# A change to a kernel

A Trainium2 kernel in raw Bass. Each change is traced through the code before it is run; then its result is given, and at the end why.

## The inputs

From the reference program:

~~~python
D_MODEL = 1024
BATCH = 1
SEQ = 512
DEPTH = 2
ATTN_HEAD_DIM = 64
ATTN_HEADS = D_MODEL // 128
ATTN_KV_HEADS = ATTN_HEADS // 4
ROPE_DIM = ATTN_HEAD_DIM // 4
ROPE_THETA = 500000.0
WINDOW = 128
ATTN_BLOCK = 128
MLSTM_HEAD_DIM = 128
MLSTM_HEADS = D_MODEL // 256
MLSTM_CHUNK = 64
CONV_WIDTH = 4
N_EXPERTS = 16
N_GROUPS = 4
EXPERTS_PER_GROUP = N_EXPERTS // N_GROUPS
TOP_K = 2
D_FF_EXPERT = D_MODEL // 2
MOE_BLOCK = 256
EPS = 1e-6
ATTN_Q_W = ATTN_HEADS * ATTN_HEAD_DIM
ATTN_KV_W = ATTN_KV_HEADS * ATTN_HEAD_DIM
MLSTM_W = MLSTM_HEADS * MLSTM_HEAD_DIM
IN_WIDTHS = (ATTN_Q_W, ATTN_KV_W, ATTN_KV_W, 2 * MLSTM_W, MLSTM_W, MLSTM_HEADS, MLSTM_HEADS, MLSTM_W, D_MODEL, D_MODEL)
D_IN = ATTN_Q_W + 2 * ATTN_KV_W + 4 * MLSTM_W + 2 * MLSTM_HEADS + 2 * D_MODEL
kernel_name = "hybrid_swa_mlstm_grouped_moe_trunk"
~~~

The reference program's inputs, by name, type and shape:

~~~text
x: float32 [1, 512, 1024]
c: float32 [1, 1024]
positions: int32 [1, 512]
ada_w: float32 [2, 1024, 6144]
ada_b: float32 [2, 6144]
norm_mix_w: float32 [2, 1024]
norm_ffn_w: float32 [2, 1024]
w_in: float32 [2, 1024, 4872]
b_igate: float32 [2, 4]
b_fgate: float32 [2, 4]
q_norm_w: float32 [2, 64]
k_norm_w: float32 [2, 64]
sinks: float32 [2, 8]
conv_w: float32 [2, 4, 1024]
conv_b: float32 [2, 1024]
mlstm_norm_w: float32 [2, 512]
w_attn_up: float32 [2, 512, 1024]
w_mlstm_up: float32 [2, 512, 1024]
w_out: float32 [2, 1024, 1024]
router_w: float32 [1024, 16]
router_bias: float32 [16]
w_gate: float32 [2, 16, 1024, 512]
w_up: float32 [2, 16, 1024, 512]
w_down: float32 [2, 16, 512, 1024]
~~~

## The kernel

This version passes the check below. Parts that the changes do not touch are left out, as marked.

~~~python
from contextlib import ExitStack
import numpy as np
import concourse.bass as bass
from concourse import mybir
ALU = mybir.AluOpType
ACT = mybir.ActivationFunctionType
F32 = mybir.dt.float32
BF16 = mybir.dt.bfloat16
I32 = mybir.dt.int32
U32 = mybir.dt.uint32
AX = mybir.AxisListType
P = 128
# ... lines 13 to 15 left out
MB = 64
# ... lines 17 to 50 left out
def trunk(nc, x, c, positions, ada_w, ada_b, norm_mix_w, norm_ffn_w, w_in, b_igate, b_fgate,
          q_norm_w, k_norm_w, sinks, conv_w, conv_b, mlstm_norm_w, w_attn_up, w_mlstm_up, w_out,
          router_w, router_bias, w_gate, w_up, w_down, out):
    _, S, D = x.shape
    DEPTH = ada_w.shape[0]
    NT = S // P
    KD = D // P
# ... lines 58 to 63 left out
    DM = 128
    E = router_w.shape[1]
# ... lines 66 to 70 left out
    MAXB = (2 * S + E * (MB - 1)) // MB
    ROWS = (MAXB * MB + P - 1) // P * P
# ... lines 73 to 76 left out
    yd = nc.dram_tensor("expert_results", [ROWS, D], F32).ap()
    xlin = nc.dram_tensor("token_rows", [S, D], F32).ap()
    xsave = nc.dram_tensor("x_kept", [S, D], F32).ap()
    with ExitStack() as ctx:
# ... lines 81 to 83 left out
        xs = sb("x_tokens", [P, NT, D])
        regA = sb("regA", [P, NT * D])
        hT = sb("h_features", [P, KD, S])
        regB = sb("regB", [P, 6 * S])
        regP = sb("regP", [P, 2 * 2 * 512])
        regU = sb("regU", [P, 2 * 516])
        vaug = sb("mlstm_v_and_one", [P, NT, HM, DM + 1])
        merged = sb("merged_features", [P, KD, S])
        xn = regA[:, :].rearrange("p (i d) -> p i d", i=NT)
# ... lines 93 to 96 left out
        qkT = regB[:, :].rearrange("p (c t) -> p c t", c=6)
        hmT = regB[:, 0:4 * S].rearrange("p (c t) -> p c t", c=4)
        num = regB[:, 4 * S:4 * S + HM * (DM + 1)].rearrange("p (h n) -> p h n", h=HM)
        pT = regP[:, :].rearrange("p (b k n) -> p b k n", b=2, k=2)
        ke = regP[:, 0:256].rearrange("p (b n) -> p b n", b=2)
        ex = regP[:, 256:512].rearrange("p (b n) -> p b n", b=2)
        wS = regP[:, 512:768].rearrange("p (b n) -> p b n", b=2)
        icb = regP[:, 768:768 + 2 * (DM + 1)].rearrange("p (b n) -> p b n", b=2)
        cst = regP[:, 1028:1028 + HM * (DM + 1)].rearrange("p (h n) -> p h n", h=HM)
        sqs = regP[:, 1544:1544 + 128]
        prm = regP[0:68, 1024:1024 + P]
        prm2 = regP[0:12, 1700:1700 + 2 * P]
        crow = regP[0:KD, 1024 + P:1024 + 2 * P]
        rt = regP[:, 0:1024]
# ... lines 111 to 114 left out
        conv_u = regU[:, :].rearrange("p (b n) -> p b n", b=2)
        tb = regU[:, 0:1024].rearrange("p (b n) -> p b n", b=2)
        gate_parts = regU[:, 519:519 + S]
        mflat = merged[:, :, :].rearrange("p a b -> p (a b)")
        small = mflat[:, 0:D]
        squares = hT[:, 0:2, :].rearrange("p a b -> p (a b)")
        head_squares = mflat[:, 1024:2048]
        xg = [mflat[0:MB, 0:D], mflat[MB:2 * MB, 0:D]]
        xT = mflat[:, 1024:1024 + KD * MB].rearrange("p (k r) -> p k r", k=KD)
        hsil = mflat[:, 1536:2048]
# ... lines 125 to 130 stand in the diff
        vflat = vaug[:, :, :, :].rearrange("p a b c -> p (a b c)")
        as8 = lambda ap: ap.rearrange("p (k n) -> p k n", k=KD)
        gate_w = [as8(ring[:, 1, :]), as8(ring[:, 3, :]), hT[:, :, :]]
        up_w = [as8(ring[:, 0, :]), as8(ring[:, 4, :]), as8(regA[:, :])]
        down_w = [[ring[:, 2, D * k:D * k + D] for k in range(FC)],
                  [regB[:, D * k:D * k + D] for k in range(FC - 1)] + [vflat[:, 0:D]],
                  [ring[:, 5, D * k:D * k + D] for k in range(FC)]]
        head_w = [as8(ring[:, 0, :]), as8(ring[:, 1, :]), as8(ring[:, 2, :]), hT[:, :, :]]
        ada_home = {"x": as8(xs[:, :, :].rearrange("p i d -> p (i d)")), "A": as8(regA[:, :]), 1: as8(ring[:, 1, :])}
        xtile = regP[:, 1024:2048].rearrange("p (k t) -> p k t", k=KD)
        rl_rows = regU[:, 0:P]
        rwa = regU[:, P:P + KD * 32].rearrange("p (k e) -> p k e", k=KD)
        idx = regU[0:MB, P:P + 32].bitcast(I32)
        idx_at = regU[0:MB, P + 32:P + 34].bitcast(I32)
        logit = regU[:, 448:512]
        lbias = regU[:, P + KD * 32:P + KD * 32 + E]
        mrow = regU[:, 0:1024].rearrange("p (b n) -> p b n", b=2)
        def sum_buf(n):
            buf = regU if n < N_HALVED else regP
            return buf[:, 512 * (n % 2):512 * (n % 2) + 512]
        ident = sb("ident", [P, P])
# ... lines 152 to 164 left out
        io64 = sb("iota64", [P, 64])
        pcol = sb("partition_number", [P, 1])
        nhalf = sb("minus_half", [P, 16])
        pc = sb("param_cols", [P, 96])
# ... lines 169 to 173 left out
        g1bc = sb("g1_rows", [P, D])
        g2bc = sb("g2_rows", [P, 512])
# ... lines 176 to 184 left out
        att = sb("att_small", [P, 2, 32])
# ... lines 186 to 190 left out
        in_block = regU[:, 512:768].bitcast(BF16).rearrange("p (j r) -> p j r", j=2 * NT)
        of_block = regU[:, 768:1024].bitcast(BF16).rearrange("p (j b) -> p j b", j=2 * NT)
        slot_u = sb("slot_index", [P, 2, NT], U32)
# ... lines 194 to 200 stand in the diff
        mix_sems, moe_sems = [], []
        def lsem(name):
# ... lines 203 to 205 left out
        def esem(name):
            s = ctx.enter_context(nc.semaphore(name))
            moe_sems.append(s)
            return s
# ... lines 210 to 218 left out
        head_sum, head_row, head_bc, head_read, param_cols, mod_ready = (gsem(n) for n in (
            "head_sum", "head_row", "head_bc", "head_read", "param_cols", "mod_ready"))
# ... lines 221 to 225 left out
        item_in = {n: lsem(f"{n}_in") for n in ("q", "kv", "mqk0", "mqk1", "mv", "mo", "ga0", "ga1", "ya", "yb",
                                                "gb0", "gb1", "wo0", "wo1")}
        x_kept = gsem("x_kept_out")
        ada_in = {at: lsem(f"ada_in_{at}") for at in ada_home}
        ada_summed, ada_total, ada_read = lsem("ada_summed"), lsem("ada_total"), lsem("ada_read")
        xg_in, y_out, idx_step = [gsem("xg_in0"), gsem("xg_in1")], esem("y_out"), esem("idx_step")
# ... lines 232 to 235 left out
        dve_step, pow_ask, pow_done = (lsem(n) for n in ("dve_step", "pow_ask", "pow_done"))
# ... lines 237 to 249 left out
        routed, tables, combined = lsem("routed"), lsem("tables"), esem("combined")
        xt_ready, xt_evac_a, xt_evac_d, gu_ready, sil_ready, hx_ready, ht_ready, ht_evac, y_ready, y_taken = (
# ... lines 252 to 257 stand in the diff
            return ap[bass.ds(l, 1)]
        def cols8(w, l, c0, n):
            return lay(w, l)[:, :, c0:c0 + n].rearrange("a (k p) n -> p (a k) n", p=P)
        SLOT = {"q": 3, "kv": 4, "mqk0": 5, "mqk1": 0, "mv": 1, "mo": 2, "ga0": 3, "ga1": 0, "ya": 1, "yb": 2,
                "gb0": 3, "gb1": 0, "wo0": 4, "wo1": 5}
        COLS = {"q": (AQ, 512), "kv": (AK, 256), "mqk0": (MQK, 512), "mqk1": (MQK + 512, 512), "mv": (MV, 512), "mo": (MO, 512),
# ... lines 264 to 266 left out
        def item(l, name):
# ... lines 268 to 270 left out
            if name in ("wo0", "wo1"):
                r = 512 * int(name[2])
                return slot(name, 4, D), lay(w_out, l)[:, r:r + 512, :].rearrange("a (k p) n -> p (a k) n", p=P)
            return slot(name, 4, D), cols8({"ya": w_attn_up, "yb": w_mlstm_up}[name], l, 0, D)
# ... lines 275 to 281 left out
        def blocks_through(eng, e):
            return eng.value_load(tabs[0:1, bass.ds(e + 32, 1)], min_val=1, max_val=MAXB)
# ... lines 284 to 293 left out
        def wait_reg(eng, sem, value):
            eng.wait_ge(sem, value)
            eng.sem_inc(passed, 1)
# ... lines 297 to 339 left out
        def _(sp):
# ... lines 341 to 359 left out
            with sp.Fori(0, DEPTH) as l:
# ... lines 361 to 366 left out
                sp.dma_start(g2bc[0:64, :], lay(ada_b, l)[:, 5 * D:5 * D + 512].to_broadcast([64, 512])).then_inc(g2_in, 16)
                sp.dma_start(g2bc[64:P, :], lay(ada_b, l)[:, 5 * D + 512:6 * D].to_broadcast([64, 512])).then_inc(g2_in, 16)
                sp.dma_start(xsave.rearrange("(i p) d -> p i d", p=P), xs[:, :, :]).then_inc(x_kept, 16)
# ... lines 370 to 374 left out
                with sp.If(l == 0):
                    sp.wait_ge(zeroed, 2)
                    sp.dma_start(yd.rearrange("(n p) d -> p n d", p=P),
                                 zeros.unsqueeze(1).to_broadcast([P, ROWS // P, D])).then_inc(rows_zeroed, 16)
# ... lines 379 to 404 left out
                def load_down(p, e):
                    if p != 1:
                        sp.dma_start(ring[:, (2, 1, 5)[p], :].rearrange("p (k n) -> p k n", k=FC), of(w_down, l, e)).then_inc(w_dn[p], 16)
                    else:
                        sp.dma_start(regB[:, :].rearrange("p (k n) -> p k n", n=D), of(w_down, l, e)[:, 0:FC - 1, :]).then_inc(w_dn[p], 16)
                        sp.dma_start(down_w[p][FC - 1].unsqueeze(1), of(w_down, l, e)[:, FC - 1:FC, :]).then_inc(w_dn[p], 16)
                def load_expert(p, e):
                    wait_reg(sp, gu_ready, blocks_through(sp, e - BUF))
                    load_gate(p, e)
                    load_up(p, e)
                    wait_reg(sp, y_ready, blocks_through(sp, e - BUF))
# ... lines 416 to 432 left out
                sp.dma_start(xs[:, :, :], xsave.rearrange("(i p) d -> p i d", p=P)).then_inc(x_back, 16)
# ... lines 434 to 445 left out
                sp.wait_ge(xt_ready, 1)
# ... lines 447 to 460 left out
                with sp.If(l < DEPTH - 1):
                    wait_reg(sp, gu_ready, blocks_through(sp, E - 3))
                    load(nxt, "q")
                    load(nxt, "kv")
                    wait_reg(sp, gu_ready, blocks_through(sp, E - 1))
                    wait_reg(sp, y_ready, blocks_through(sp, E - 1))
                with sp.If(l == DEPTH - 1):
                    for i in range(NT):
                        sp.wait_ge(combined, i + 1)
                        sp.dma_start(out[0, P * i:P * i + P, :], xs[:, i, :]).then_inc(out_done, 16)
            sp.wait_ge(out_done, 16 * NT)
        @block.gpsimd
        def _(pool):
            po = nc.gpsimd
# ... lines 475 to 480 left out
            po.memset(wgz[:, :, :], 0.0).then_inc(zeroed, 1)
            pool.wait_ge(zeroed, 1)
            po.memset(cz[:, :, :], 0.0)
            po.memset(zeros, 0.0).then_inc(zeroed, 1)
# ... lines 485 to 492 left out
            po.affine_select(out=mask[:, 0:P], in_=mask[:, 0:P], compare_op=ALU.is_gt, fill=NEG, base=0,
                             pattern=[[1, P]], channel_multiplier=-1)
            po.affine_select(out=mask[:, P:256], in_=mask[:, P:256], compare_op=ALU.is_ge, fill=NEG, base=0,
                             pattern=[[-1, P]], channel_multiplier=1)
            po.affine_select(out=maskT[:, :], in_=maskT[:, :], compare_op=ALU.is_ge, fill=NEG, base=0,
                             pattern=[[1, P]], channel_multiplier=-1)
            po.affine_select(out=triu[:, :], in_=onesb[:, :], compare_op=ALU.is_gt, fill=0.0, base=0,
                             pattern=[[1, P]], channel_multiplier=-1)
            for k in range(8):
                po.memset(thr[:, k:k + 1], float(MB * k) if k else -1.0)
            for g in range(4):
                po.memset(iog[:, g:g + 1], float(g - 8))
            po.iota(pcol[:, :], pattern=[[0, 1]], base=0, channel_multiplier=1, allow_small_or_imprecise_dtypes=True)
            pc_link(po.iota(io64[:, :], pattern=[[1, 64]], base=0, channel_multiplier=0, allow_small_or_imprecise_dtypes=True))
            def power(n, dst, src):
                pool.wait_ge(pow_ask, n)
                w = src.shape[1]
                po.tensor_tensor(dst, src, nhalf[:, 0:w], ALU.pow).then_inc(pow_done, 1)
            def head_power(t):
                for i in range(NT):
                    wait_head(pool, head_sq, t, NT, i + 1)
                    po.tensor_scalar(ss[:, i:i + 1], ss[:, i:i + 1], 1.0 / D, EPS, ALU.mult, ALU.add).then_inc(head_ask, 1)
                    wait_head(pool, head_ask, t, NT, i + 1)
                    po.tensor_tensor(rs[:, i:i + 1], ss[:, i:i + 1], nhalf[:, 0:1], ALU.pow).then_inc(head_pow, 1)
            head_power(0)
            pool.sem_inc(moe_done, 1)
            with pool.Fori(0, DEPTH) as l:
                start_layer(pool, l)
                pool.wait_ge(h1_ready, 2 * NT)
                po.memset(rstack[:, :], 0.0).then_inc(stack_zero, 1)
# ... lines 523 to 526 left out
                for j in range(KD):
                    pool.wait_ge(tb_sum, j + 1)
                    po.tensor_tensor(merged[:, j, :], merged[:, j, :], tb[:, j % 2, :], ALU.add).then_inc(merged_ready, 1)
                for i in range(NT):
                    power(9 + i, rs[:, 4 + i:5 + i], ss[:, 4 + i:5 + i])
                def gather_rows(p, index):
                    po.indirect_dma_start(out=xg[p], out_offset=None, in_=xlin,
                                          in_offset=bass.IndirectOffsetOnAxis(ap=index, axis=0)).then_inc(xg_in[p], 16)
                wait_reg(pool, moe_cleared, l + 1)
                wait_reg(pool, rows_out, l * (16 * NT) + 16 * NT)
                pool.wait_ge(idx_there, 1)
# ... lines 538 to 544 stand in the diff
                    wait_reg(pool, xt_ready, b + 1)
                    with pool.If(b % 2 == 0):
                        po.tensor_copy(idx_at[:, 0:1], idx[:, bass.ds(b + 2, 1)]).then_inc(idx_step, 1)
                        wait_reg(pool, idx_step, b + 1)
                        gather_rows(0, idx_at[:, 0:1])
                    with pool.Else():
# ... lines 551 to 559 stand in the diff
                    head_power(l + 1)
                pool.sem_inc(moe_done, 1)
        @block.scalar
        def _(act):
            ac = nc.scalar
            act.dma_start(xs[:, :, :], x.rearrange("a (i p) d -> p (a i) d", p=P)).then_inc(x_in, 16)
            act.wait_ge(c_cols, 1)
            ac.activation(cz[:, :, 0], ps[2][:, 0:KD], ACT.Silu).then_inc(act_const, 1)
            def square(t, i):
                ac.activation(head_squares, xs[:, i, :], ACT.Square, accum_out=ss[:, i:i + 1]).then_inc(head_sq, 1)
            def normalise(t, i):
                wait_head(act, head_pow, t, NT, i + 1)
                ac.activation(xn[:, i, :], xs[:, i, :], ACT.Copy, scale=rs[:, i:i + 1]).then_inc(head_xn, 1)
            def h1_evac(i):
                act.wait_ge(h1_ready, 2 * i + 1)
                for k in range(4):
                    ins = ac.activation(hT[:, k, P * i:P * i + P], h1_bank(i, 0)[:, P * k:P * k + P], ACT.Identity, scale=A1[:, k:k + 1],
                                        bias=modc[:, k:k + 1])
                ins.then_inc(h1_low, 1)
# ... lines 579 to 590 left out
            normalise(0, NT - 1)
            head_rows(0)
            act.sem_inc(moe_done, 1)
# ... lines 594 to 603 stand in the diff
                    ac.activation(qk_rows[:, i, 0:512], bank[:, :], ACT.Copy)
                    if i >= 1:
                        act.wait_ge(qk_sq, i)
                    ac.activation(small[:, 0:512], bank[:, :], ACT.Square).then_inc(free, 1)
                    if i == 0:
                        h1_evac(2)
                        h1_evac(3)
                    bank, free = ready(act, "kv", i)
# ... lines 612 to 645 left out
                def att_exp(u):
                    n, g = u // HKV, u % HKV
                    lo = 0 if n else P
# ... lines 649 to 734 left out
                for i in range(NT):
# ... lines 736 to 738 left out
                    ac.activation(squares, xs[:, i, :], ACT.Square, accum_out=ss[:, 4 + i:5 + i]).then_inc(ffn_sq, 1)
# ... lines 740 to 744 left out
                    act.dma_start(xlin[P * i:P * i + P, :], xn[:, i, :]).then_inc(rows_out, 16)
                act.wait_ge(z_there, 1)
                ac.activation(rt[:, 0:64], logit, ACT.Exp, scale=-1.0).then_inc(z_there, 1)
# ... lines 748 to 754 stand in the diff
                                             scale=A2[:, k:k + 1], bias=modc[:, 24 + k:25 + k])
                    last.then_inc(xt_evac_a, 1)
                def silu_():
                    ac.activation(hsil[64:P, :], ps[3][0:64, :], ACT.Silu).then_inc(sil_ready, 1)
                def h_evac():
                    ac.activation(hxT[:, :, :].rearrange("p k r -> p (k r)"), ps[4][:, 0:FC * MB], ACT.Copy).then_inc(ht_evac, 1)
                def store_rows(b):
                    wait_reg(act, y_taken, b + 2)
                    for h in range(2):
                        act.dma_start(yd[bass.ds(b * MB, MB), 512 * h:512 * h + 512], yb[64 * h:64 * h + 64, :]).then_inc(y_out, 16)
                act.wait_ge(xt_ready, 1)
                xt_act()
                act.wait_ge(gu_ready, 1)
                silu_()
                act.wait_ge(xt_ready, 2)
# ... lines 770 to 776 stand in the diff
                    xt_act()
# ... lines 778 to 784 stand in the diff
                    for i in range(NT):
                        act.wait_ge(combined, i + 1)
                        square(l + 1, i)
# ... lines 788 to 796 stand in the diff
            te = nc.tensor
            pe.wait_ge(c_in, 16)
            pe.wait_ge(pool_const, 2)
            te.transpose(ps[2][:, 0:KD], crow, ident[0:KD, 0:KD]).then_inc(c_cols, 1)
# ... lines 801 to 808 left out
                    ins = te.matmul(bank[:, q:q + 1], rows[:, P * q:P * q + P], ones[:, 0:1], start=True, stop=True)
                return ins
# ... lines 811 to 818 stand in the diff
                        pe.wait_ge(head_in[j], 16)
                        if j >= 2:
# ... lines 821 to 831 left out
            param_columns(0)
# ... lines 833 to 835 left out
            with pe.Fori(0, DEPTH) as l:
# ... lines 837 to 853 left out
                def h1_transposes(i):
                    wait_reg(pe, head_xn, l * NT + i + 1)
                    if i >= 2:
                        pe.wait_ge(h1_low, i - 1)
                        pe.wait_ge(h1_high, i - 1)
                    for k in range(KD):
                        ins = te.transpose(h1_bank(i, k // 4)[:, P * (k % 4):P * (k % 4) + P], xn[:, i, P * k:P * k + P], ident[:, :])
                        if k % 4 == 3:
                            ins.then_inc(h1_ready, 1)
                def token_group(name, i, w):
                    arrived(pe, name)
                    bank = take(name, i)
                    wv = slot(name, 8, w)
                    for k in range(KD):
                        ins = te.matmul(bank[:, 0:w], hT[:, k, P * i:P * i + P], wv[:, k, :], start=(k == 0), stop=(k == KD - 1))
                    ins.then_inc(pj_ready, 1)
                def feature_group(name, m, rhs, kn, w):
                    part = name if w == D else f"{name}{m // (w // P)}"
# ... lines 872 to 874 left out
                    c0 = P * (m % (w // P))
                    for k in range(kn):
# ... lines 877 to 891 stand in the diff
                    g = k % 4
                    ins = te.matmul(bank[32 * g:32 * g + 32, :], wgz[:, k, :], hT[:, k, :], start=(k < 4), stop=(k >= 4))
                ins.then_inc(pj_ready, 1)
                def qk_transposes(i):
                    pe.wait_ge(qk_ready, i + 1)
                    for name, c0, n in (("qT", 0, 4), ("kT", 4, 2)):
                        bank = take(name, i)
                        for m in range(n):
                            ins = te.transpose(bank[:, P * m:P * m + P], qk_rows[:, i, P * (c0 + m):P * (c0 + m) + P], ident[:, :])
# ... lines 901 to 921 left out
                def att_ptrans(u):
# ... lines 923 to 926 left out
                    for kb in range(0 if n else 1, 2):
                        for h in range(4):
                            ins = te.transpose(att_t[kb][:, P * h:P * h + P], prob[:, u % 2, h, P * kb:P * kb + P], ident[:, :])
# ... lines 930 to 963 left out
                for h in range(HM):
                    bank = take("mubc", h)
                    te.matmul(bank[:, :], ident[0:HM, h:h + 1].to_broadcast([HM, P]), rows4[:, 5, :], start=True, stop=True).then_inc(pj_ready, 1)
# ... lines 967 to 1081 left out
                for j in range(2 * NT):
                    ins = te.matmul(ps[7][0:MB, P:P + 64], in_block[:, j, :], of_block[:, j, :], start=(j == 0), stop=(j == 2 * NT - 1))
                ins.then_inc(idx_sum, 1)
                pe.wait_ge(tables, 1)
                nb = te.value_load(tabs[0:1, 47:48], min_val=E, max_val=MAXB)
                start_experts(pe, l)
                nb1 = te.value_load(tabs[0:1, 48:49], min_val=E - 1, max_val=MAXB - 1)
                rows_before = [te.value_load(tabs[0:1, 50 + p:51 + p], min_val=0, max_val=DEPTH * 16 * (MAXB // 2 + 1)) for p in range(2)]
                def x_transposes(p):
                    for k in range(KD):
                        ins = te.transpose(ps[(2, 6)[k % 2]][:, MB * k:MB * k + MB], xg[p][:, P * k:P * k + P],
                                           ident[MB * p:MB * p + MB, MB * p:MB * p + MB])
                    ins.then_inc(xt_ready, 1)
                def gate_up(p):
# ... lines 1096 to 1099 left out
                    ins.then_inc(gu_ready, 1)
                def h_transposes(b):
                    wait_reg(pe, hx_ready, b + 1)
                    for k in range(FC):
                        ins = te.transpose(ps[4][:, MB * k:MB * k + MB], hx[:, P * k:P * k + P], ident[0:MB, 0:MB])
                    ins.then_inc(ht_ready, 1)
                def down(p):
# ... lines 1107 to 1110 left out
                    ins.then_inc(y_ready, 1)
                def in_buffer(e, products, sems, each, held):
# ... lines 1113 to 1115 left out
                    with pe.If(e % BUF == 0):
                        there(0)
                    with pe.Else():
                        with pe.If(e % BUF == 1):
# ... lines 1120 to 1124 left out
                pe.wait_ge(xt_evac_a, 1)
                pe.wait_ge(xt_evac_d, 1)
                pe.wait_ge(w_gu[0], 32)
# ... lines 1128 to 1133 stand in the diff
                    e0 = te.value_load(tabs[0:1, bass.ds(b, 1)], min_val=0, max_val=E - 1)
                    pe.wait_ge(xt_evac_a, b + 2)
                    pe.wait_ge(xt_evac_d, b + 2)
                    in_buffer(e1, gate_up, w_gu, (32, 32, 32), (0, 0, 0))
                    with pe.If(b % 2 == 0):
# ... lines 1139 to 1141 left out
                        wait_reg(pe, xg_in[1], rows_before[1] + (b // 2) * 16 + 32)
                        x_transposes(1)
                    pe.wait_ge(ht_evac, b + 1)
# ... lines 1145 to 1157 stand in the diff
            ve = nc.vector
            cstep = [0]
# ... lines 1160 to 1164 left out
            clink(ve.tensor_tensor(fold[:, :], ident[:, 0:E], ident[:, 32:32 + E], ALU.add))
            clink(ve.tensor_tensor(fold[:, :], fold[:, :], ident[:, 64:64 + E], ALU.add))
            clink(ve.tensor_tensor(fold[:, :], fold[:, :], ident[:, 96:96 + E], ALU.add))
# ... lines 1168 to 1176 left out
            def hlink(ins):
                hn[0] += 1
                ins.then_inc(head_step, 1)
                dve.wait_ge(head_step, hn[0])
# ... lines 1181 to 1188 stand in the diff
                ve.sem_inc(mod_ready, 1)
            head_cols(0)
            ve.sem_inc(head_read, 1)
            for j in range(HEAD_ADA):
                dve.wait_ge(head_bc, j + 1)
                hlink(ve.tensor_copy(modc[:, 4 * j:4 * j + 4], ps[2 + j % 2][:, 0:4]))
# ... lines 1195 to 1197 left out
            def h1_evac(i):
                dve.wait_ge(h1_ready, 2 * i + 2)
                for k in range(4, KD):
                    ins = ve.tensor_scalar(hT[:, k, P * i:P * i + P], h1_bank(i, 1)[:, P * (k - 4):P * (k - 4) + P], A1[:, k:k + 1], modc[:, k:k + 1],
                                           ALU.mult, ALU.add)
# ... lines 1203 to 1209 stand in the diff
            for f in range(HALF):
                ins = ve.tensor_scalar(rt[:, 64:96].rearrange("p (i f) -> p i f", f=HALF)[:, :, f], rt[:, 4:8], float(inv[f]), None, ALU.mult)
            hlink(ins)
            parts, rest = [], 2.0 * np.pi
            for bits in (8, 8, 8):
                e = np.floor(np.log2(rest)) - (bits - 1)
                parts.append(float(np.floor(rest / 2.0 ** e) * 2.0 ** e))
                rest -= parts[-1]
            parts.append(float(rest))
            BIG = 12582912.0
            hlink(ve.tensor_copy(rt[:, 96:128], rt[:, 64:96]))
            for off, shift, last in ((64, 0.0, 0.0), (96, 0.25, float(np.pi / 2))):
                a, k = rt[:, off:off + 32], rt[:, 128:160]
                hlink(ve.tensor_scalar(k, a, float(1.0 / (2.0 * np.pi)), shift, ALU.mult, ALU.add))
                hlink(ve.tensor_scalar(k, k, BIG, None, ALU.add))
                hlink(ve.tensor_scalar(k, k, -BIG, None, ALU.add))
                for part in parts:
                    hlink(ve.scalar_tensor_tensor(a, k, -part, a, ALU.mult, ALU.add))
# ... lines 1228 to 1233 stand in the diff
                asks = [0]
                def link(ins):
                    n[0] += 1
                    ins.then_inc(dve_step, 1)
                    dve.wait_ge(dve_step, n[0])
# ... lines 1239 to 1242 left out
                def mod_chunk(n):
# ... lines 1244 to 1251 left out
                    elif j in (10, 11):
                        r = 64 * (j - 10)
                        wait_reg(dve, g2_in, l * 32 + 32)
                        link(ve.tensor_tensor(g2bc[r:r + 64, :], bank[r:r + 64, :], g2bc[r:r + 64, :], ALU.add))
# ... lines 1256 to 1258 left out
                    if not ahead and j == 9:
                        link(ve.tensor_tensor(modc[:, 24:40], modc[:, 24:40], pc[:, 80:96], ALU.add))
                        link(ve.scalar_tensor_tensor(A2[:, :], modc[:, 32:40], 1.0, pc[:, 72:80], ALU.add, ALU.mult))
# ... lines 1262 to 1272 left out
                ve.tensor_scalar(wmc[:, :], pc[:, 48:52], 0.5, None, ALU.mult)
                h1_evac(2)
                h1_evac(3)
# ... lines 1276 to 1320 left out
                def att_max(u):
                    nb_, g = u // HKV, u % HKV
                    lo = 0 if nb_ else P
# ... lines 1324 to 1335 left out
                def att_norm(u):
                    nb_ = u // HKV
                    lo = 0 if nb_ else P
# ... lines 1339 to 1415 left out
                def m_state(u):
# ... lines 1417 to 1424 left out
                    kv = ps[6 + u % 2][:, 0:DM + 1]
# ... lines 1426 to 1492 left out
                for i in range(NT):
                    for h in range(2):
# ... lines 1495 to 1497 left out
                        ve.tensor_tensor(xs[:, i, 512 * h:512 * h + 512], xs[:, i, 512 * h:512 * h + 512], regP[:, 0:512], ALU.add).then_inc(x_upd, 1)
# ... lines 1499 to 1558 left out
                link(ve.tensor_scalar(o1, o1, 1.0, None, ALU.is_le))
# ... lines 1560 to 1567 left out
                cmp, nbk, cum, base, cnt = r(532, 128), r(660, 16), r(676, 16), r(692, 16), r(708, 64)
# ... lines 1569 to 1572 left out
                link(ve.tensor_tensor_scan(cum, ones[:, 0:E], nbk, 0.0, ALU.mult, ALU.add))
                link(ve.tensor_tensor(base, cum, nbk, ALU.subtract))
                link(ve.scalar_tensor_tensor(by_token(cnt), base.unsqueeze(1).to_broadcast([P, NT, E]), float(MB), by_token(bank[:, 0:64]),
                                             ALU.mult, ALU.add))
                lo, hi = r(776, 4), r(772, 4)
                link(ve.scalar_tensor_tensor(ms, cnt, 1.0, one, ALU.add, ALU.mult))
                ve.tensor_reduce(hi, by_token(ms), AX.X, ALU.max)
                link(ve.tensor_reduce(lo, by_token(ms), AX.X, ALU.add))
                link(ve.tensor_tensor(lo, lo, hi, ALU.subtract))
                block, row = r(780, 2 * NT), r(788, 2 * NT)
                link(ve.tensor_scalar(block, r(772, 2 * NT), 1.0 / MB, 0.5 / MB - 0.5 - 1.0 / MB, ALU.mult, ALU.add))
                link(ve.tensor_scalar(block, block, BIG, None, ALU.add))
                link(ve.tensor_scalar(block, block, -BIG, None, ALU.add))
                link(ve.scalar_tensor_tensor(row, block, -float(MB), r(772, 2 * NT), ALU.mult, ALU.add))
                ve.scalar_tensor_tensor(in_block, io64[:, :].unsqueeze(1).to_broadcast([P, 2 * NT, 64]), 1.0,
                                        row.unsqueeze(2).to_broadcast([P, 2 * NT, 64]), ALU.add, ALU.is_equal)
                at_block, at_tile = of_block[:, :, 0:32], of_block[:, :, 32:64]
                link(ve.tensor_tensor(at_block, io64[:, 0:32].unsqueeze(1).to_broadcast([P, 2 * NT, 32]),
                                      block.unsqueeze(2).to_broadcast([P, 2 * NT, 32]), ALU.is_equal))
                link(ve.tensor_tensor(at_tile.rearrange("p (k i) b -> p k i b", k=2), at_block.rearrange("p (k i) b -> p k i b", k=2),
                                      io64[:, 0:NT].unsqueeze(1).unsqueeze(3).to_broadcast([P, 2, NT, 32]), ALU.mult))
# ... lines 1594 to 1596 left out
                link(ve.tensor_copy(r(800, 32)[0:MB], ps[7][0:MB, P:P + 32]))
                link(ve.scalar_tensor_tensor(idx[:, :], ps[7][0:MB, P + 32:P + 64], float(P), r(800, 32)[0:MB], ALU.mult, ALU.add))
                ve.sem_inc(idx_there, 1)
                tb32, first = regP[0:1, 1152:1664], regP[0:1, 1664:1696]
                link(ve.tensor_tensor(tb32.rearrange("p (b e) -> p b e", e=E), cum[0:1, :].unsqueeze(1).to_broadcast([1, 32, E]),
                                      io64[0:1, 0:32].unsqueeze(2).to_broadcast([1, 32, E]), ALU.is_le))
# ... lines 1603 to 1608 stand in the diff
                ve.sem_inc(tables, 1)
                half = rows_seen[:, 2:3]
                link(ve.tensor_scalar(half, cum[0:1, E - 1:E], 0.5, -0.25, ALU.mult, ALU.add))
# ... lines 1612 to 1614 left out
                link(ve.tensor_scalar(rows_seen[:, 3:4], cum[0:1, E - 1:E], 16.0, 16.0, ALU.mult, ALU.add))
                link(ve.tensor_tensor(rows_seen[:, 3:4], rows_seen[:, 3:4], half, ALU.subtract))
                for k, at in ((1, hi), (0, lo)):
                    ins = ve.tensor_scalar(slot_u[:, k, :], at, 1.0, None, ALU.subtract)
                link(ins)
                for k, at in enumerate((lo, hi)):
                    link(ve.tensor_tensor(by_token(big), by_token(ms), at.unsqueeze(2).to_broadcast([P, NT, E]), ALU.is_equal))
                    link(ve.tensor_tensor(big, big, s_, ALU.mult))
                    link(ve.tensor_reduce(wsel[:, k, :], by_token(big), AX.X, ALU.add))
                link(ve.tensor_tensor(red, wsel[:, 0, :], wsel[:, 1, :], ALU.add))
                link(ve.reciprocal(red, red))
                link(ve.tensor_tensor(wsel[:, :, :], wsel[:, :, :], red.unsqueeze(1).to_broadcast([P, 2, NT]), ALU.mult))
# ... lines 1627 to 1681 stand in the diff
_INS = ["x", "c", "positions", "ada_w", "ada_b", "norm_mix_w", "norm_ffn_w", "w_in", "b_igate", "b_fgate",
        "q_norm_w", "k_norm_w", "sinks", "conv_w", "conv_b", "mlstm_norm_w", "w_attn_up", "w_mlstm_up",
# ... lines 1684 to 1697 left out
~~~

## The check

Each version is built for the chip and then run in the instruction-level simulator with its race detector on. The run must end, and the outputs must be finite and agree with the reference within bounds. A version can fail by a data race, a semaphore race, a deadlock, NaN or inf, wrong values, a read of memory that it has not written, or a refusal by the build. The simulator fills memory that was never written with NaN and refuses most reads of bytes that still belong to an earlier tile.

## Change 1, to the kernel above

~~~diff
--- before.py
+++ after.py
@@ -125,6 +125,10 @@
         hx = mflat[0:MB, 2048:2560]
         hxT = mflat[:, 2560:2560 + FC * MB].rearrange("p (k r) -> p k r", k=FC)
         yb = mflat[:, 3072:3584]
+        kept = [mflat[:, 3584:4096], yb]
+        picks = regU[:, 256:1024].rearrange("p (i n) -> p i n", i=NT)
+        pick_part = [regP[:, 512 * k:512 * k + 512].rearrange("p (i a r) -> p i a r", i=NT, a=2) for k in range(2)]
+        pickT = [regP[:, 512 * a:512 * a + 512] for a in range(2)]
         rows4 = mflat[0:HM, D:D + 6 * S].rearrange("p (r t) -> p r t", r=6)
         zeros = vaug[:, :, :, :].rearrange("p a b c -> p (a b c)")[:, 0:D]
         yg = [hT[:, :, :].rearrange("p a b -> p (a b)").rearrange("p (i d) -> p i d", i=NT), xn]
@@ -194,7 +198,11 @@
         wsel = sb("gate_weights", [P, 2, NT])
         tabs = sb("block_tables", [1, 64], I32)
         rows_seen = tabs[0:1, 56:60].bitcast(F32)
+        kept_at = att[:, 0, 0:16].rearrange("p (a k i) -> p a k i", a=2, k=2)
+        kept_from = att[:, 0, 16:17]
+        wfar = att[:, 1, 0:8].rearrange("p (k i) -> p k i", k=2)
         ps = [ctx.enter_context(nc.psum_tensor(f"bank{b}", [P, 512], F32)) for b in range(8)]
+        kept_bank = [ps[0:2], ps[2:4], ps[6:8], ps[0:2]]
         pj = ps[0:2]
         att_s = [ps[2], ps[3]]
         att_t = [ps[4], ps[5]]
@@ -252,6 +260,8 @@
             esem(n) for n in ("xt_ready", "xt_evac_a", "xt_evac_d", "gu_ready", "sil_ready", "hx_ready",
                               "ht_ready", "ht_evac", "y_ready", "y_taken"))
         w_gu = [esem(f"w_gate_up{p}") for p in range(BUF)]
+        picks_built, picks_turned, picks_taken, kept_ready, kept_read = (esem(n) for n in (
+            "picks_built", "picks_turned", "picks_taken", "kept_ready", "kept_read"))
         DN = (16, 32, 16)
         out_done, passed = gsem("out_done"), gsem("passed")
         def lay(ap, l):
@@ -538,7 +548,6 @@
                 gather_rows(0, idx[:, 0:1])
                 gather_rows(1, idx[:, 1:2])
                 pool.wait_ge(tables, 1)
-                nb = po.value_load(tabs[0:1, 47:48], min_val=E, max_val=MAXB)
                 nb1 = po.value_load(tabs[0:1, 48:49], min_val=E - 1, max_val=MAXB - 1)
                 start_experts(pool, l)
                 with pool.Fori(0, nb1) as b:
@@ -551,9 +560,10 @@
                         po.tensor_copy(idx_at[:, 1:2], idx[:, bass.ds(b + 2, 1)]).then_inc(idx_step, 1)
                         wait_reg(pool, idx_step, b + 1)
                         gather_rows(1, idx_at[:, 1:2])
-                for k in range(2):
-                    wait_reg(pool, y_out, (nb if k else blocks_through(po, E - 2)) * 32 + 32)
-                    for i in range(NT):
+                nb2 = po.value_load(tabs[0:1, 49:50], min_val=E - 2, max_val=MAXB - 2)
+                wait_reg(pool, y_out, nb2 * 32 + 32)
+                for i in range(NT):
+                    for k in range(2):
                         po.indirect_dma_start(out=yg[k][:, i, :], out_offset=None, in_=yd,
                                               in_offset=bass.IndirectOffsetOnAxis(ap=slot_u[:, k, i:i + 1], axis=0)).then_inc(yg_in[k][i], 16)
                 with pool.If(l < DEPTH - 1):
@@ -594,10 +604,10 @@
             start_layer(act, 0)
             act.wait_ge(mod_ready, 1)
             h1_evac(0)
-            h1_evac(1)
             act.wait_ge(angles, 1)
             ac.activation(sinr[:, :, :].rearrange("p i f -> p (i f)"), rt[:, 64:96], ACT.Sin).then_inc(act_const, 1)
             ac.activation(cosr[:, :, :].rearrange("p i f -> p (i f)"), rt[:, 96:128], ACT.Sin).then_inc(act_const, 1)
+            h1_evac(1)
             with act.Fori(0, DEPTH) as l:
                 for i in range(NT):
                     bank, free = ready(act, "q", i)
@@ -748,7 +758,7 @@
                 act.wait_ge(tables, 1)
                 nb = ac.value_load(tabs[0:1, 47:48], min_val=E, max_val=MAXB)
                 start_experts(act, l)
-                nb1 = ac.value_load(tabs[0:1, 48:49], min_val=E - 1, max_val=MAXB - 1)
+                nb2 = ac.value_load(tabs[0:1, 49:50], min_val=E - 2, max_val=MAXB - 2)
                 def xt_act():
                     for k in range(0, KD, 2):
                         last = ac.activation(xT[:, k, :], ps[2][:, MB * k:MB * k + MB], ACT.Identity,
@@ -770,7 +780,7 @@
                 xt_act()
                 act.wait_ge(ht_ready, 1)
                 h_evac()
-                with act.Fori(0, nb1) as b:
+                with act.Fori(0, nb2) as b:
                     act.wait_ge(gu_ready, b + 2)
                     silu_()
                     act.wait_ge(xt_ready, b + 3)
@@ -778,7 +788,12 @@
                     act.wait_ge(ht_ready, b + 2)
                     h_evac()
                     store_rows(b)
-                store_rows(nb1)
+                act.wait_ge(gu_ready, nb)
+                silu_()
+                act.wait_ge(xt_ready, nb + 1)
+                xt_act()
+                act.wait_ge(ht_ready, nb)
+                h_evac()
                 with act.If(l < DEPTH - 1):
                     start_layer(act, l + 1)
                     wait_reg(act, mod_ready, l + 2)
@@ -788,9 +803,10 @@
                         wait_head(act, head_sq, l + 1, NT, i + 1)
                         if i:
                             normalise(l + 1, i - 1)
-                        if i >= 2:
-                            h1_evac(i - 2)
+                        if i == 2:
+                            h1_evac(0)
                     normalise(l + 1, NT - 1)
+                    h1_evac(1)
                 act.sem_inc(moe_done, 1)
         @block.tensor
         def _(pe):
@@ -811,8 +827,8 @@
             def param_columns(t):
                 wait_head(pe, params_in, t, 7 * 16, 7 * 16)
                 for r in range(2):
-                    te.transpose(ps[2][:, P + 16 * r:P + 16 * r + 12], prm2.rearrange("t (p r) -> t r p", r=2)[:, r, :], ident[0:12, 0:12])
-                te.transpose(ps[2][:, 0:68], prm, ident[0:68, 0:68]).then_inc(param_cols, 1)
+                    te.transpose(ps[7][:, P + 16 * r:P + 16 * r + 12], prm2.rearrange("t (p r) -> t r p", r=2)[:, r, :], ident[0:12, 0:12])
+                te.transpose(ps[7][:, 0:68], prm, ident[0:68, 0:68]).then_inc(param_cols, 1)
             def head_mods():
                 for j in range(HEAD_ADA + 1):
                     if j < HEAD_ADA:
@@ -877,15 +893,16 @@
                         ins = te.matmul(bank[:, :], wv[:, k, c0:c0 + P], rhs[:, k, :], start=(k == 0), stop=(k == kn - 1))
                     ins.then_inc(pj_ready, 1)
                 h1_transposes(0)
-                h1_transposes(1)
                 for i in range(NT):
                     pe.wait_ge(h1_low, i + 1)
                     pe.wait_ge(h1_high, i + 1)
                     token_group("q", i, 512)
                     if i == 0:
+                        h1_transposes(1)
                         h1_transposes(2)
+                    token_group("kv", i, 256)
+                    if i == 0:
                         h1_transposes(3)
-                    token_group("kv", i, 256)
                 bank = take("gates")
                 wait_reg(pe, spreads_in, l * 8 * 16 + 8 * 16)
                 for k in range(KD):
@@ -1128,6 +1145,11 @@
                 gate_up(0)
                 wait_reg(pe, xg_in[1], rows_before[1] + 16)
                 x_transposes(1)
+                pe.wait_ge(picks_built, 1)
+                for a in range(2):
+                    for i in range(NT):
+                        ins = te.transpose(ps[a][:, P * i:P * i + P], picks[:, i, MB * a:MB * a + P], ident[:, :])
+                ins.then_inc(picks_turned, 1)
                 h_transposes(0)
                 with pe.Fori(0, nb1) as b:
                     e1 = te.value_load(tabs[0:1, bass.ds(b + 1, 1)], min_val=0, max_val=E - 1)
@@ -1145,13 +1167,30 @@
                     pe.wait_ge(y_taken, b + 1)
                     in_buffer(e0, down, w_dn, DN, HELD)
                     h_transposes(b + 1)
+                with pe.If(l < DEPTH - 1):
+                    param_columns(l + 1)
                 pe.wait_ge(ht_evac, nb)
                 pe.wait_ge(y_taken, nb)
                 last = (E - 1) % BUF
                 wait_reg(pe, w_dn[last], (l + 1) * (HELD[last] * DN[last]))
                 down(last)
-                with pe.If(l < DEPTH - 1):
-                    param_columns(l + 1)
+                def kept_rows(i, a):
+                    for h in range(2):
+                        ins = te.matmul(kept_bank[i][h][:, :], pickT[(a + h) % 2][64 * h:64 * h + 64, P * i:P * i + P], kept[a][64 * h:64 * h + 64, :],
+                                        start=(a == 0), stop=(a == 1))
+                    if a == 1:
+                        ins.then_inc(kept_ready, 1)
+                pe.wait_ge(picks_taken, 1)
+                kept_rows(0, 0)
+                kept_rows(1, 0)
+                pe.wait_ge(y_taken, nb + 1)
+                kept_rows(0, 1)
+                kept_rows(1, 1)
+                for i in (2, 3):
+                    if i == 3:
+                        pe.wait_ge(kept_read, 1)
+                    kept_rows(i, 0)
+                    kept_rows(i, 1)
                 pe.sem_inc(moe_done, 1)
         @block.vector
         def _(dve):
@@ -1181,8 +1220,8 @@
             def head_cols(t):
                 wait_head(dve, param_cols, t, 1, 1)
                 ve.tensor_copy(pc[:, 72:96].rearrange("p (m r) -> p m r", r=2),
-                               ps[2][:, P:P + 32].rearrange("p (r m) -> p m r", r=2)[:, 0:12, :])
-                hlink(ve.tensor_copy(pc[:, 0:68], ps[2][:, 0:68]))
+                               ps[7][:, P:P + 32].rearrange("p (r m) -> p m r", r=2)[:, 0:12, :])
+                hlink(ve.tensor_copy(pc[:, 0:68], ps[7][:, 0:68]))
             def head_mod(raw):
                 hlink(ve.tensor_tensor(modc[:, 0:16], raw, pc[:, 52:68], ALU.add))
                 hlink(ve.scalar_tensor_tensor(A1[:, :], modc[:, 8:16], 1.0, pc[:, 0:8], ALU.add, ALU.mult))
@@ -1203,7 +1242,6 @@
                 ins.then_inc(h1_high, 1)
             start_layer(dve, 0)
             h1_evac(0)
-            h1_evac(1)
             dve.wait_ge(pos_in, 16)
             hlink(ve.tensor_copy(rt[:, 4:8], rt[:, 0:4].bitcast(I32)))
             inv = np.power(np.float32(THETA), -(np.arange(0, ROPE, 2, dtype=np.float32) / np.float32(ROPE)), dtype=np.float32)
@@ -1228,6 +1266,7 @@
                 hlink(ve.tensor_scalar(a, a, last, None, ALU.add))
                 hlink(ve.tensor_scalar(a, a, 3.1415925, -3.1415925, ALU.min, ALU.max))
             ve.sem_inc(angles, 1)
+            h1_evac(1)
             dve.wait_ge(act_const, 3)
             with dve.Fori(0, DEPTH) as l:
                 n = [0]
@@ -1603,6 +1642,7 @@
                 link(ve.tensor_reduce(first, tb32.rearrange("p (b e) -> p b e", e=E), AX.X, ALU.add))
                 ve.tensor_copy(tabs[0:1, 0:32], first)
                 ve.tensor_copy(tabs[0:1, 32:48], cum[0:1, :])
+                ve.tensor_scalar(tabs[0:1, 49:50], cum[0:1, E - 1:E], 2.0, None, ALU.subtract)
                 link(ve.tensor_scalar(tabs[0:1, 48:49], cum[0:1, E - 1:E], 1.0, None, ALU.subtract))
                 link(ve.tensor_tensor(rows_seen[:, 0:2], rows_seen[:, 0:2], rows_seen[:, 2:4], ALU.add))
                 link(ve.tensor_copy(tabs[0:1, 50:52], rows_seen[:, 0:2]))
@@ -1627,55 +1667,113 @@
                 start_experts(dve, l)
                 nb = ve.value_load(tabs[0:1, 47:48], min_val=E, max_val=MAXB)
                 nb1 = ve.value_load(tabs[0:1, 48:49], min_val=E - 1, max_val=MAXB - 1)
+                nb2 = ve.value_load(tabs[0:1, 49:50], min_val=E - 2, max_val=MAXB - 2)
                 def xt_dve():
                     for k in range(1, KD, 2):
                         last = ve.tensor_scalar(xT[:, k, :], ps[6][:, MB * k:MB * k + MB], A2[:, k:k + 1], modc[:, 24 + k:25 + k], ALU.mult, ALU.add)
                     last.then_inc(xt_evac_d, 1)
-                def y_row():
-                    ve.tensor_tensor(yb, ps[5][:, :], g2bc[:, :], ALU.mult).then_inc(y_taken, 1)
+                def y_row(to):
+                    ve.tensor_tensor(to, ps[5][:, :], g2bc[:, :], ALU.mult).then_inc(y_taken, 1)
+                def h_row():
+                    ve.tensor_tensor(hx, ps[3][64:P, :], hsil[64:P, :], ALU.mult).then_inc(hx_ready, 1)
+                def build_picks():
+                    link(ve.tensor_scalar(kept_from, cum[:, E - 1:E], float(MB), -2.0 * MB, ALU.mult, ALU.add))
+                    for k, at in enumerate((lo, hi)):
+                        for a in range(2):
+                            ve.tensor_scalar(kept_at[:, a, k, :], at, kept_from, 1.0 + MB * a, ALU.subtract, ALU.subtract)
+                        ins = ve.scalar_tensor_tensor(wfar[:, k, :], at, kept_from, wsel[:, k, :], ALU.is_le, ALU.mult)
+                    link(ins)
+                    for k in range(2):
+                        for i in range(NT):
+                            for a in range(2):
+                                ins = ve.tensor_scalar(pick_part[k][:, i, a, :], io64[:, :], kept_at[:, a, k, i:i + 1], wsel[:, k, i:i + 1],
+                                                       ALU.is_equal, ALU.mult)
+                    link(ins)
+                    ve.tensor_tensor(picks[:, :, 0:P].rearrange("p i (a r) -> p i a r", a=2), pick_part[0], pick_part[1], ALU.add)
+                    ve.tensor_tensor(picks[:, :, P:P + MB], pick_part[0][:, :, 0, :], pick_part[1][:, :, 0, :], ALU.add).then_inc(picks_built, 1)
                 ve.sem_inc(y_taken, 1)
                 ve.sem_inc(y_out, 32)
                 dve.wait_ge(xt_ready, 1)
                 xt_dve()
+                build_picks()
                 dve.wait_ge(sil_ready, 1)
-                ve.tensor_tensor(hx, ps[3][64:P, :], hsil[64:P, :], ALU.mult).then_inc(hx_ready, 1)
+                h_row()
                 dve.wait_ge(xt_ready, 2)
                 xt_dve()
-                with dve.Fori(0, nb1) as b:
+                dve.wait_ge(picks_turned, 1)
+                for a in range(2):
+                    ins = ve.tensor_copy(pickT[a], ps[a][:, :])
+                ins.then_inc(picks_taken, 1)
+                with dve.Fori(0, nb2) as b:
                     dve.wait_ge(sil_ready, b + 2)
                     dve.wait_ge(ht_ready, b + 1)
-                    ve.tensor_tensor(hx, ps[3][64:P, :], hsil[64:P, :], ALU.mult).then_inc(hx_ready, 1)
+                    h_row()
                     dve.wait_ge(xt_ready, b + 3)
                     xt_dve()
                     dve.wait_ge(y_ready, b + 1)
                     dve.wait_ge(y_out, b * 32 + 32)
-                    y_row()
-                dve.wait_ge(y_ready, nb)
-                dve.wait_ge(y_out, nb * 32)
-                y_row()
-                def combine(k, i):
+                    y_row(yb)
+                dve.wait_ge(sil_ready, nb)
+                dve.wait_ge(ht_ready, nb1)
+                h_row()
+                dve.wait_ge(xt_ready, nb + 1)
+                xt_dve()
+                dve.wait_ge(y_ready, nb1)
+                y_row(kept[0])
+                def far(k, i):
                     dve.wait_ge(yg_in[k][i], l * 16 + 16)
-                    hlink(ve.scalar_tensor_tensor(xs[:, i, :], yg[k][:, i, :], wsel[:, k, i:i + 1], xs[:, i, :], ALU.mult, ALU.add))
+                    hlink(ve.scalar_tensor_tensor(xs[:, i, :], yg[k][:, i, :], wfar[:, k, i:i + 1], xs[:, i, :], ALU.mult, ALU.add))
+                def near(i):
+                    dve.wait_ge(kept_ready, i + 1)
+                    for h in range(2):
+                        ins = ve.tensor_tensor(xs[:, i, 512 * h:512 * h + 512], xs[:, i, 512 * h:512 * h + 512], kept_bank[i][h][:, :], ALU.add)
+                    hlink(ins)
+                    ve.sem_inc(kept_read, 1)
+                def last_row():
+                    dve.wait_ge(y_ready, nb)
+                    dve.wait_ge(y_out, nb2 * 32 + 32)
+                    y_row(kept[1])
+                def whole():
+                    ve.sem_inc(combined, 1)
                 ve.sem_clear(head_step)
                 with dve.If(l < DEPTH - 1):
                     hn[0] = 0
                     head_cols(l + 1)
                     head_mod(modn[:, :])
-                    for i in range(NT):
-                        combine(0, i)
-                    for i in range(NT):
-                        combine(1, i)
-                        ve.sem_inc(combined, 1)
+                    far(0, 0)
+                    far(1, 0)
+                    last_row()
+                    far(0, 1)
+                    near(0)
+                    whole()
+                    near(1)
+                    near(2)
+                    far(1, 1)
+                    whole()
+                    near(3)
                     start_layer(dve, l + 1)
                     h1_evac(0)
+                    for i in (2, 3):
+                        far(0, i)
+                        far(1, i)
+                        whole()
                     h1_evac(1)
                 with dve.If(l == DEPTH - 1):
                     hn[0] = 0
-                    for i in range(NT):
-                        combine(0, i)
-                    for i in range(NT):
-                        combine(1, i)
-                        ve.sem_inc(combined, 1)
+                    far(0, 0)
+                    far(1, 0)
+                    last_row()
+                    far(0, 1)
+                    near(0)
+                    whole()
+                    far(1, 1)
+                    near(1)
+                    whole()
+                    for i in (2, 3):
+                        far(0, i)
+                        far(1, i)
+                        near(i)
+                        whole()
                 dve.sem_inc(moe_done, 1)
 def program(nc, args):
     trunk(nc, *args)
~~~

### Trace

1. Hunks in order.
   - Views: `kept` (mflat 3584:4096 and `yb` at 3072:3584), `picks` (regU 256:1024, four by 192), `pick_part` and `pickT` (regP 0:1024).
   - `kept_at`, `kept_from`, `wfar` in `att`; `kept_bank` = ps0-1, ps2-3, ps6-7, ps0-1.
   - Five new esems.
   - Pool: one wait `y_out >= nb2*32+32`, then eight gathers, i outermost.
   - Act: `h1_evac(1)` later, loop over nb2, peeled trip without a store, `h1_evac(0)` at i == 2 in the tail.
   - PE: parameter transposes to ps7 and earlier, `h1_transposes` reordered, pick transposes, `kept_rows`.
   - DVE: `head_cols` from ps7, `tabs[49]`, `build_picks`, peeled trips, `far`/`near`/`last_row`, and for l < DEPTH-1 `h1_evac(0)` before the `far` calls of i = 2, 3.

2. Pick arithmetic. `lo`/`hi` hold row+1, since `slot_u` subtracts 1. `kept_from` = 64·nb − 128. `kept_at` for a = 0 is row − 64(nb−2), and for a = 1 it is 64 less. `wfar` keeps wsel where row+1 ≤ 64(nb−2). Each row therefore counts once, as far or as kept.

3. Pick layout. Columns 0:64 are part 0, 64:128 part 1, 128:192 part 0 again. The slice for a = 1 is 64:192, inside 192. So `pickT[0]` has part 0 below and part 1 above, and `pickT[1]` the reverse. `pickT[(a + h) % 2][64*h:...]` gives part a for both h. Both operands start at partition 64h. Within `kept_rows`, bank `[i][h]` is written only by row half h, so no two of its row tiles share a bank.

4. Are `cum`, `lo`, `hi` lost when regP 512:1024 is overwritten? `cum` is read by the `kept_from` instruction, `lo` and `hi` by the kept_at and wfar instructions, and `link(ins)` follows before `pick_part` is written. `pickT` overwrites `pick_part` only after `picks_turned`, which follows `picks_built`. That order holds.

5. `link` uses `dve_step`, an lsem, after `start_experts(dve, l)`. If the mix semaphores are cleared then, the count would break. The body of `start_experts` and the clearing lines are left out, so this stays open and carries no finding.

6. Counts with nb = 20, nb1 = 19, nb2 = 18. `y_taken` starts at 1; 18 loop rows give 19; `kept[0]` gives 20, which PE awaits as nb; `kept[1]` gives 21 = nb+1. `y_out` starts at 32 and 18 stores give 608 = 18·32+32, the value Pool and `last_row` await. Act's last store waits for y_taken 19, which is reached. `xt_ready` reaches 2+19 = 21 = nb+1, and both evacuators take it. The counts balance.

7. May the gathers overwrite hT and regA while they are weights of buffer 2? Expert 14 is the last user, at latest block nb−2 = 18, since expert 15 holds the last block. Store 17 is issued after `act.wait_ge(gu_ready, b + 2)` with b = 17, which is 19, so gate_up of blocks 0..18 is complete. The earlier wait removes no needed order.

8. Banks for `kept_rows`. ps0-1: PE waits `picks_taken`. ps2: Act's last xt_act precedes its last h_evac, and PE waits `ht_evac` nb. ps6 and ps7 (xt_dve, head_cols): both reads precede the DVE row that raises y_taken to nb+1, awaited before `kept_rows(2, 0)`. Reuse of ps0-1 for i = 3 waits for `kept_read` 1, after near(0). No collision here.

9. Sums per token tile for l = 0. Tile 0: far, far, near, whole. Tile 1: far(0,1), near(1), far(1,1), whole. Tiles 2 and 3: near early, then both fars, then whole. Each `combined` increment follows complete sums.

10. The moved `h1_evac(0)` on DVE needs its bytes checked. It writes `hT[:, k, P * i:P * i + P]` for k = 4..7, i = 0. hT is [P, 8, 512] flat, so these are columns 2048:2176, 2560:2688, 3072:3200 and 3584:3712. The unchanged line `yg = [hT[:, :, :]...rearrange("p (i d) -> p i d", i=NT), xn]` puts `yg[0][:, 2, :]` at 2048:3072 and `yg[0][:, 3, :]` at 3072:4096. The writes hit gathered rows of tiles 2 and 3.

11. Are those rows consumed or at least landed by then? The branch runs `near(3)`, `start_layer(dve, l + 1)`, `h1_evac(0)`, and only then `far(0, 2)`, whose `dve.wait_ge(yg_in[k][i], ...)` is the only printed wait for that gather. Before the change every combine came first. Gathers (0,0), (1,0), (0,1), (1,1) were awaited, but (0,2) and (0,3) were not. Issue on the Pool queue does not help: the Trainium skill states under "Two DMAs through the same engine are not ordered" that only the completion semaphore says data has landed.

12. Could `h1_evac(0)` be held by something that implies those gathers? It waits `h1_ready` 2, from h1_transposes(0), which needs `head_xn` NT+1. Act's normalise(1, 0) runs after `combined` 2, which DVE raised before near(3). Nothing on that path touches `yg_in[0][2]`. So it is reachable with no deadlock, and the write is unordered with the DMA writes of the same bytes. Should the gather land first, `far(0, 2)` adds normalised features of layer 1 instead of expert rows; should it land last, hT of layer 1 is damaged. Both are wrong.

13. Act's part of `h1_evac(0)` writes k = 0..3, flat 0:2048, tiles 0 and 1, after `combined` 3; those were read. xn, the home of yg[1], is normalised per tile after its own `combined`. Only the DVE half offends.

14. The new transposes order: T0, q0, T1, T2, kv0, T3. T2 waits h1_low/high 1, T3 waits 2, and both engines evacuate tile 1 before their loops, needing only T1. Act's evacuation of tile 3 follows T3, which does not need Act's kv read. There is no cycle.

15. Weighing: the overwrite of `yg[0]` tiles 2 and 3 in layer 0 is certain in program order, and its first form is a DVE write unordered against gather DMAs. The race detector is expected to report that before outputs are compared. Wrong values are the result should the detector miss it; the unseen clearing of `dve_step` is the remaining alternative. Forecast: a data race on hT.

Verdict before the run: it fails with a data race (chance of passing: 5 in 100).

### Result

The version failed with a semaphore race.

~~~text
SemaphoreRace: SP (I-349) clears semaphore 177:dve_step from 389 to 0 but is not ordered after these increments of it, which may then land after it:
  DVE (I-4707) (incremented it to 387)
  DVE (I-4714) (incremented it to 388)
  DVE (I-4731) (incremented it to 389)
~~~

## Trying a fix

The message names SP's clear of `dve_step` from 389 to 0 and DVE increments to 387, 388 and 389. `build_picks` has exactly three `link` calls, on `kept_from`, `wfar` and the last `pick_part`. The change placed them after `start_experts(dve, l)`, likely DVE's report that lets SP clear the mix semaphores. DVE's own waits on `dve_step` tell SP nothing, the gap step 5 left open. The chains need a semaphore that only DVE clears. `head_step` serves, zeroed first because its value differs between layers; moving the picks earlier would delay DVE's report. The second fault stands in steps 10 to 12: `h1_evac(0)` overwrites `yg[0]` tiles 2 and 3. Both `far(0, i)` reads must precede it; `far(1, i)` reads `xn` and may follow.

~~~diff
--- before.py
+++ after.py
@@ -1678,10 +1678,12 @@
                     ve.tensor_tensor(hx, ps[3][64:P, :], hsil[64:P, :], ALU.mult).then_inc(hx_ready, 1)
                 def build_picks():
-                    link(ve.tensor_scalar(kept_from, cum[:, E - 1:E], float(MB), -2.0 * MB, ALU.mult, ALU.add))
+                    ve.sem_clear(head_step)
+                    hn[0] = 0
+                    hlink(ve.tensor_scalar(kept_from, cum[:, E - 1:E], float(MB), -2.0 * MB, ALU.mult, ALU.add))
                     for k, at in enumerate((lo, hi)):
                         for a in range(2):
                             ve.tensor_scalar(kept_at[:, a, k, :], at, kept_from, 1.0 + MB * a, ALU.subtract, ALU.subtract)
                         ins = ve.scalar_tensor_tensor(wfar[:, k, :], at, kept_from, wsel[:, k, :], ALU.is_le, ALU.mult)
-                    link(ins)
+                    hlink(ins)
                     for k in range(2):
                         for i in range(NT):
@@ -1689,5 +1691,5 @@
                                 ins = ve.tensor_scalar(pick_part[k][:, i, a, :], io64[:, :], kept_at[:, a, k, i:i + 1], wsel[:, k, i:i + 1],
                                                        ALU.is_equal, ALU.mult)
-                    link(ins)
+                    hlink(ins)
                     ve.tensor_tensor(picks[:, :, 0:P].rearrange("p i (a r) -> p i a r", a=2), pick_part[0], pick_part[1], ALU.add)
                     ve.tensor_tensor(picks[:, :, P:P + MB], pick_part[0][:, :, 0, :], pick_part[1][:, :, 0, :], ALU.add).then_inc(picks_built, 1)
@@ -1752,8 +1754,9 @@
                     whole()
                     near(3)
+                    for i in (2, 3):
+                        far(0, i)
                     start_layer(dve, l + 1)
                     h1_evac(0)
                     for i in (2, 3):
-                        far(0, i)
                         far(1, i)
                         whole()
~~~

DVE no longer increments `dve_step` after its report, and `head_step` counts 1 to 3 from a clear, each awaited, before the existing second clear. `h1_evac(0)` now follows both reads of its bytes; Pool's gathers wait for nothing it supplies, so no cycle appears. The risks are another user of `head_step` in left-out lines, and bank or buffer conflicts of the picks that the early stop hid. A pass is more likely than not. Chance of passing: 71 in 100.

The patched version passed the check.

The run confirms the two mends together; neither was tried alone, and the patched version was not run on a chip. The patch cures the reported fault. It also puts DVE's `h1_evac(0)` after the gathers of `far(0, 2)` and `far(0, 3)`, the order that the second fault lacked. "The chains need a semaphore that only DVE clears" is too narrow: any semaphore that only DVE increments would serve if each of its clears is ordered before or after these increments and DVE's waits for them, and the waits count from the right value. What `start_experts` reports was guessed, marked "likely"; its body and SP's clear are in left-out lines.

## Why change 1 failed

A clear must be ordered after every increment that it could erase; the message gives this rule. Before the change, the printed `link` calls all preceded `start_experts(dve, l)`, and the DVE tail chained through `hlink`.

A chip could be harmed as well. The Trainium skill, under "Trainium Architecture — The Big Picture", says that engines synchronise only through semaphores. A clear before the first late increment leaves 1 where DVE waits for 387, so it hangs. This was not run on a chip.

The trace in hindsight. Step 5 had the fault in hand and dropped it: "The body of `start_experts` and the clearing lines are left out, so this stays open and carries no finding." Printed lines supported a warning, though not a proof, since the clear itself is left out. The kernel makes its semaphores with `lsem`, `esem` and `gsem`, and keeps two lists, `mix_sems` and `moe_sems`. `dve_step` is an `lsem`, and every new semaphore of the change is an `esem`. Step 15 then ranked step 10's overwrite first, although `build_picks` comes far earlier in the expert phase.

The finding of steps 10 to 12 stands on the code: `h1_evac(0)` writes hT columns from 2048 up before `far(0, 2)` has waited for its gather into the same bytes. The failing run stopped without reporting it. The patched version removes it by running `far(0, 2)` and `far(0, 3)` before `h1_evac(0)`. The counts in step 6 recount correctly.

To carry over. When a change adds a counted wait helper such as `link` to a later phase, check which semaphore it increments, and whether the engine has already signalled the point after which another engine clears that semaphore's family.
